# A change to a kernel

A Trainium2 kernel in Tile for eight cores. Each change is traced through the code before it is run; then its result is given, and at the end why.

## The inputs

From the reference program:

~~~python
D_MODEL = 1024
BATCH = 1
SEQ = 1024
DEPTH = 1
CHUNK = 64
CONV_WIDTH = 512
CONV_GROUPS = 8
CONV_TAPS = 3
N_HEADS = 8
HEAD_DIM = 64
ATTN_WIDTH = N_HEADS * HEAD_DIM
D_FF = 4 * D_MODEL
Q_BLOCK = 128
N_MOD = 6
EPS = 1e-6
IN_COLS = 3 * CONV_WIDTH + 3 * ATTN_WIDTH + 2 * D_MODEL
kernel_name = "hybrid_shortconv_stickbreaking_block"
_drawn_inputs = setup_float32
def setup_float32(seed: int = 0) -> dict:
    key = jax.random.key(0)
    ks = jax.random.split(key, 16)
    f32 = jnp.float32
    L, D = DEPTH, D_MODEL
    def nrm(k, shape, fan_in):
        return jax.random.normal(k, shape, f32) * (fan_in ** -0.5)
    def gain(k):
        return 1.0 + 0.05 * jax.random.normal(k, (L, D), f32)
    return {
        "x": jax.random.normal(ks[0], (BATCH, SEQ, D), f32),
        "c": jax.random.normal(ks[1], (BATCH, D), f32),
        "w_ada": nrm(ks[2], (L, D, N_MOD * D), D) * 0.5,
        "b_ada": 0.01 * jax.random.normal(ks[3], (L, N_MOD * D), f32),
        "g_pre_mix": gain(ks[4]),
        "g_post_mix": gain(ks[5]),
        "g_pre_mlp": gain(ks[6]),
        "g_post_mlp": gain(ks[7]),
        "w_in": nrm(ks[8], (L, D, IN_COLS), D),
        "conv_w": nrm(ks[9], (L, CONV_TAPS, CONV_WIDTH), CONV_TAPS),
        "w_proj_conv": nrm(ks[10], (L, CONV_WIDTH, D), CONV_WIDTH),
        "w_proj_attn": nrm(ks[11], (L, ATTN_WIDTH, D), ATTN_WIDTH),
        "w_out": nrm(ks[12], (L, D, D), D),
        "w_mlp_in": nrm(ks[13], (L, D, D_FF), D),
        "w_mlp_out": nrm(ks[14], (L, D_FF, D), D_FF),
    }
def setup_float32(seed=0):
    import zlib
    import numpy as np
    out = dict(_drawn_inputs(seed))
    spreads = {}
    factors = {'b_ada': 3.55, 'g_post_mlp': 2.777}
    for name, (base, spread) in spreads.items():
        noise = np.random.default_rng([zlib.crc32(name.encode()), seed]).standard_normal(out[name].shape)
        drawn = base * np.exp(spread * noise) if base else spread * noise
        out[name] = __import__('jax').numpy.asarray(drawn.astype(out[name].dtype))
    for name, factor in factors.items():
        out[name] = (out[name] * factor).astype(out[name].dtype)
    return out
def setup_inputs():
    return {k: jnp.asarray(v).astype(jnp.bfloat16) for k, v in setup_float32(0).items()}
~~~

## The kernel

This version passes the check below. Parts that the changes do not touch are left out, as marked.

~~~python
from contextlib import ExitStack
from concourse import mybir, bass
import concourse.tile as tile
from concourse.libnrt import PhysicalAddress, get_dma_mask_from_physical, logical_to_physical_core_id
ACT = mybir.ActivationFunctionType
ALU = mybir.AluOpType
AX = mybir.AxisListType
BF = mybir.dt.bfloat16
F32 = mybir.dt.float32
ET = mybir.EngineType
G8 = [list(range(8))]
SH = ("core_a", "core_b", "hbm")
EPS = 1e-6
NEG = 30000.0
def input_shard_spec():
    return {
        "x": (None, SH, None),
        "w_ada": (None, SH, None),
        "c": (None, SH),
        "conv_w": (None, None, SH),
        "w_mlp_in": (None, None, "hbm"),
        "w_mlp_out": (None, "hbm", None),
    }
def kernel(tc, ins, outs):
    nc = tc.nc
    x_in = ins["x"][0]
    out = outs[0][0]
    pid = nc.partition_id()
    es = ExitStack()
    with es:
        sb = es.enter_context(tc.sbuf_pool(name="sb", bufs=1))
        ps = es.enter_context(tc.psum_pool(name="ps", bufs=1))
        es1 = ExitStack()
        s1 = es1.enter_context(tc.sbuf_pool(name="s1", bufs=1))
        es.enter_context(tc.manual_schedule(engines={ET.PE, ET.Activation, ET.DVE, ET.Pool, ET.SP}))
        def mm_tile(name):
            return ps.tile([128, 512], F32, name=name, tag="mm", bufs=2)
        def zz_tile(name):
            return ps.tile([128, 512], F32, name=name, tag="zz", bufs=4)
        def tp_tile(name):
            return ps.tile([128, 8, 128], BF, name=name, tag="tp", bufs=1)
        def acc_tile(name):
            return ps.tile([128, 512], F32, name=name, tag="acc", bufs=1)
        def small(name, n=1, dt=F32):
            return sb.tile([128, n], dt, name=name)
        def slot(m):
            return 2 * (m % 4) + m // 4
        xr = s1.tile([128, 1024], BF, name="xr")
        nc.sync.dma_start(out=xr[:], in_=x_in)
        wada = s1.tile([128, 6144], BF, name="wada")
        wa_in = ins["w_ada"][0]
        cT = small("cT", 1, BF)
        nc.sync.dma_start(out=cT[:], in_=ins["c"][:, :].rearrange("b p -> p b"))
        nc.sync.dma_start(out=wada[:, 0:2048], in_=wa_in[:, 0:2048])
        epst = small("epst")
        nc.gpsimd.memset(epst[:], EPS)
        dsq = small("dsq")
        nc.scalar.activation(dsq[:], epst[:], ACT.Sqrt)
        ones = small("ones", 128, BF)
        nc.gpsimd.memset(ones[:], 1.0)
        cst = sb.tile([128, 512], BF, name="cst")
        ident = cst[:, 0:128]
        ntri = cst[:, 128:256]
        nones = cst[:, 256:384]
        maskb = cst[:, 384:512]
        nc.gpsimd.affine_select(ident, ones[:], [[-1, 128]], ALU.is_equal, 0.0, base=0, channel_multiplier=1)
        nc.gpsimd.memset(nones, -1.0)
        nc.gpsimd.affine_select(ntri, nones, [[-1, 128]], ALU.is_ge, 0.0, base=0, channel_multiplier=1)
        nc.gpsimd.memset(maskb, -NEG)
        nc.gpsimd.affine_select(maskb, maskb, [[-1, 128]], ALU.is_ge, 0.0, base=0, channel_multiplier=1)
        prm = s1.tile([128, 128], BF, name="prm")
        nc.vector.memset(prm[:], 0.0)
        prm2 = s1.tile([128, 128], BF, name="prm2")
        nc.vector.memset(prm2[:], 0.0)
        w_in = ins["w_in"][0]
        wraw = s1.tile([128, 8, 640], BF, name="wraw")
        gates = []
        def wcol(s):
            d = nc.sync.dma_start(out=wraw[:, :, 64 * s:64 * s + 64], in_=w_in[:, bass.ds(pid * 64 + 512 * s, 64)].rearrange("(k p) n -> p k n", p=128))
            while gates:
                after(d, gates.pop(), "gate")
        wcol(3)
        wcol(2)
        nc.sync.dma_start(out=prm[0:48, :], in_=ins["b_ada"][0].rearrange("(j p) -> j p", p=128))
        nc.sync.dma_start(out=prm[48:56, :], in_=ins["g_pre_mix"][0].rearrange("(j p) -> j p", p=128))
        wcol(4)
        nc.sync.dma_start(out=prm2[0:8, :], in_=ins["g_pre_mlp"][0].rearrange("(j p) -> j p", p=128))
        wcol(5)
        chain = []
        depth = [4]
        def hold():
            gates.append(nc.gpsimd.nop())
        def after(d, inst, why):
            tc.add_manual_dep(d.ins, inst.ins.name, mybir.DependencyInfo(mybir.DependencyClass.Sync, mybir.DependencyReason.DATA), reason=why)
        def bulk(dst, src):
            d = nc.sync.dma_start(out=dst, in_=src)
            while gates:
                after(d, gates.pop(), "gate")
            if len(chain) >= depth[0]:
                after(d, chain[-depth[0]], "throttle")
            chain.append(d)
        zcol = small("zcol", 128, BF)
        nc.vector.memset(zcol[:], 0.0)
        onesm = small("onesm", 128, BF)
        nc.gpsimd.memset(onesm[:], 1.0 / 128.0)
        eps2 = small("eps2")
        nc.gpsimd.memset(eps2[:], EPS * EPS)
        mgA = sb.tile([128, 9, 16], F32, name="mgA")
        mgB = sb.tile([128, 8, 32], F32, name="mgB")
        HK = [(0, 1), (1, 1), (2, 2), (4, 2), (6, 2)]
        hTq = [s1.tile([128, 8, n, 128], BF, name="hT%d" % k0) for k0, n in HK]
        def hk(k):
            i = max(i for i, (k0, n) in enumerate(HK) if k0 <= k)
            return hTq[i], k - HK[i][0]
        tG = [sb.tile([128, 8, 2, 64], BF, name="tG%d" % w) for w in range(2)]
        Ec = sb.tile([64, 8, 128], BF, name="Ec")
        Ea = sb.tile([64, 8, 128], BF, name="Ea")
        junk = s1.tile([128, 1024], BF, name="junk")
        ssh = small("ssh", 2)
        sse = small("sse")
        rsx = small("rsx")
        nc.scalar.activation(junk[:, 0:512], xr[:, 0:512], ACT.Square, scale=1.0 / 32.0, accum_out=ssh[:, 0:1])
        nc.vector.scalar_tensor_tensor(junk[:, 512:1024], xr[:, 512:1024], 1.0 / 1024.0, xr[:, 512:1024], ALU.mult, ALU.mult, accum_out=ssh[:, 1:2])
        nc.vector.tensor_scalar(sse[:], ssh[:, 1:2], EPS, None, ALU.add)
        nc.scalar.activation(rsx[:], ssh[:, 0:1], ACT.Sqrt, bias=sse[:])
        nc.vector.reciprocal(rsx[:], rsx[:])
        dg = small("dg", 128, BF)
        nc.vector.tensor_scalar(dg[:], ident, rsx[:], None, ALU.mult)
        def keep_warm(n, w=512):
            warm = acc_tile("warm")
            for _ in range(n):
                if w <= 128:
                    nc.tensor.matmul(warm[:, 0:w], lhsT=zcol[:], rhs=zcol[:, 0:w], start=True, stop=True)
                else:
                    nc.tensor.matmul(warm[:, 0:w], lhsT=ident, rhs=cst[:, 0:w], start=True, stop=True)
        keep_warm(22, 128)
        mpA = mm_tile("mpA")
        xrp = ps.tile([128, 8, 128], BF, name="xrp", tag="zz", bufs=4)
        xrT = sb.tile([128, 8, 128], BF, name="xrT")
        for k in range(8):
            nc.tensor.transpose(xrp[:, slot(k), :], xr[:, k * 128:(k + 1) * 128], ident)
        keep_warm(5, 128)
        xp = [zz_tile("xp") for _ in range(2)]
        xT = s1.tile([128, 8, 128], BF, name="xT")
        for j in range(16):
            nc.tensor.matmul(mpA[:, j:j + 1], lhsT=wada[:, j * 128:(j + 1) * 128], rhs=cT[:], start=True, stop=True)
        for k in range(8):
            nc.tensor.matmul(xp[k // 4][:, (k % 4) * 128:(k % 4 + 1) * 128], lhsT=xr[:, k * 128:(k + 1) * 128], rhs=dg[:], start=True, stop=True)
        msA = small("msA", 16)
        nc.vector.tensor_copy(msA[:], mpA[:, 0:16])
        def xevac(k0, n, eng):
            dst = xT[:, k0:k0 + n, :].rearrange("p k t -> p (k t)")
            src = xp[k0 // 4][:, (k0 % 4) * 128:(k0 % 4 + n) * 128]
            eng(dst, src)
        xevac(0, 1, nc.vector.tensor_copy)
        xevac(1, 1, nc.scalar.copy)
        xevac(2, 2, nc.vector.tensor_copy)
        xevac(4, 4, nc.scalar.copy)
        nc.scalar.copy(xrT[:], xrp[:])
        prmT_ps = mm_tile("prmT_ps")
        nc.tensor.matmul(prmT_ps[:, 0:128], lhsT=prm[:], rhs=ident, start=True, stop=True)
        prmT = small("prmT", 128)
        nc.vector.tensor_copy(prmT[:], prmT_ps[:, 0:128])
        nc.vector.tensor_copy(mgA[:, 8, 0:8], prmT_ps[:, 0:8])
        nc.vector.tensor_scalar(mgA[:, 8, 8:16], prmT_ps[:, 8:16], 1.0, None, ALU.add)
        cs = ExitStack()
        cc = cs.enter_context(tc.collective(replica_groups=G8, shared_outs=[mgA[:, 0:8, :]] + [t[:] for t in hTq] + [mgB[:], tG[0][:], tG[1][:], Ec[:], Ea[:]], sems=10))
        sA, sB, sAt, sGA, sGB = cc.sems[:5]
        sC = sB
        sX = cc.sems[5:10]
        iA = cc.remote_dma_broadcast_einops(mgA[:, 0:8, :], msA[:], remote_sem=sA, repeat="R p f -> S p R f")
        iX = [cc.remote_dma_broadcast_einops(hTq[i][:].rearrange("p r k t -> p r (k t)"), xT[:, k0:k0 + n, :].rearrange("p k t -> p (k t)"), remote_sem=sX[i], repeat="R p f -> S p R f") for i, (k0, n) in enumerate(HK)]
        hold()
        cc.wait_inc(sA, iA, acquire=[mgA[:, 0:8, :]])
        keep_warm(8)
        def mod_sum(mg, lo, n, nm):
            md = small("md" + nm, n)
            nc.vector.tensor_reduce(md[:], mg[:].rearrange("p r j -> p j r"), axis=AX.X, op=ALU.add)
            nc.vector.tensor_tensor(md[:], md[:], prmT[:, lo:lo + n], ALU.add)
            return md
        md1 = small("md1", 16)
        nc.vector.tensor_reduce(md1[:], mgA[:].rearrange("p r j -> p j r"), axis=AX.X, op=ALU.add)
        gs1 = small("gs1", 8)
        nc.vector.tensor_tensor(gs1[:], md1[:, 8:16], prmT[:, 48:56], ALU.mult)
        sh1 = small("sh1", 8, BF)
        for i in range(len(HK)):
            cc.wait_inc(sX[i], iX[i], acquire=[hTq[i][:]])
        wt = s1.tile([128, 8, 640], BF, name="wt")
        def wscale(k, lo, hi, act=False, pool=False):
            if act:
                nc.scalar.activation(wt[:, k, lo:hi], wraw[:, k, lo:hi], ACT.Copy, scale=gs1[:, k:k + 1])
            elif pool:
                nc.gpsimd.tensor_scalar(wt[:, k, lo:hi], wraw[:, k, lo:hi], gs1[:, k:k + 1], None, ALU.mult)
            else:
                nc.vector.tensor_scalar(wt[:, k, lo:hi], wraw[:, k, lo:hi], gs1[:, k:k + 1], None, ALU.mult)
        wscale(0, 128, 256)
        wscale(1, 128, 256)
        wscale(0, 256, 384, act=True)
        wscale(1, 256, 384, act=True)
        for k in range(2, 8):
            wscale(k, 128, 384, act=(k % 4 == 2))
        nc.vector.tensor_copy(sh1[:], md1[:, 0:8])
        dsp = small("dsp")
        nc.scalar.activation(dsp[:], epst[:], ACT.Softplus)
        wcol(0)
        wcol(1)
        nc.sync.dma_start(out=prm2[8:16, :], in_=ins["g_post_mix"][0].rearrange("(j p) -> j p", p=128))
        nc.sync.dma_start(out=prm2[16:24, :], in_=ins["g_post_mlp"][0].rearrange("(j p) -> j p", p=128))
        for i in range(2):
            nc.sync.dma_start(out=prm2[32:35, 64 * i:64 * i + 64], in_=ins["conv_w"][0])
        nc.sync.dma_start(out=wraw[:, :, 384:640], in_=w_in[:, bass.ds(pid * 256 + 3072, 256)].rearrange("(k p) n -> p k n", p=128))
        for q in range(4):
            bulk(wada[:, 2048 + 1024 * q:3072 + 1024 * q], wa_in[:, 2048 + 1024 * q:3072 + 1024 * q])
        wpc = sb.tile([128, 4, 1024], BF, name="wpc")
        wpa = sb.tile([128, 4, 1024], BF, name="wpa")
        wo = sb.tile([128, 8, 1024], BF, name="wo")
        for dst, nm in ((wpc, "w_proj_conv"), (wpa, "w_proj_attn")):
            for h in range(4):
                bulk(dst[:, h:h + 1, :], ins[nm][0][128 * h:128 * (h + 1), :].rearrange("(s p) n -> p s n", p=128))
        for h, n in [(0, 1), (1, 1), (2, 1), (3, 1), (4, 1), (5, 1), (6, 2)]:
            bulk(wo[:, h:h + n, :], ins["w_out"][0][128 * h:128 * (h + n), :].rearrange("(k p) n -> p k n", p=128))
        w1 = ins["w_mlp_in"][0]
        w2 = ins["w_mlp_out"][0]
        NG = 4
        wis, wos = [], []
        def load_group(g, pool, bufs):
            a = pool.tile([128, 8, 512], BF, name="wi", tag="w8", bufs=bufs)
            b = pool.tile([128, 4, 1024], BF, name="wmo", tag="w8", bufs=bufs)
            wis.append(a)
            wos.append(b)
            for h in range(4):
                bulk(a[:, 2 * h:2 * h + 2, :], w1[256 * h:256 * (h + 1), g * 512:(g + 1) * 512].rearrange("(k p) n -> p k n", p=128))
                yield
            for h in range(4):
                bulk(b[:, h:h + 1, :], w2[g * 512 + 128 * h:g * 512 + 128 * (h + 1), :].rearrange("(k p) n -> p k n", p=128))
                yield
        loads = [load_group(0, sb, 4), load_group(1, sb, 4)]
        def load(n):
            for _ in range(n):
                while loads and next(loads[0], "end") == "end":
                    loads.pop(0)
        load(6)
        bias = small("bias", 5)
        bq = small("bq")
        bg = small("bg", 2)
        def biasmm(gs):
            pb = acc_tile("pb")
            for g in gs:
                for k in range(8):
                    nc.tensor.matmul(pb[:, g:g + 1], lhsT=wraw[:, k, g * 128:(g + 1) * 128], rhs=sh1[:, k:k + 1], start=(k == 0), stop=(k == 7))
            for lo, hi in ((0, 1), (1, 3), (3, 5)):
                if lo in gs:
                    nc.vector.tensor_copy(bias[:, lo:hi], pb[:, lo:hi])
        def hx(k, c):
            t, i = hk(k)
            return t[:, 4 * c:4 * c + 4, i, :]
        def proj(p, g, c, ks):
            for k in ks:
                nc.tensor.matmul(p[:], lhsT=wt[:, k, g * 128:(g + 1) * 128], rhs=hx(k, c), start=(k == 0), stop=(k == 7))
        qT = s1.tile([128, 1024], BF, name="qT")
        nc.gpsimd.memset(qT[64:128, :], 0.0)
        kvT = s1.tile([128, 1024], BF, name="kvT")
        vN = s1.tile([128, 8, 128], BF, name="vN")
        nc.gpsimd.memset(vN[:, :, 64:128], 0.0)
        bS = s1.tile([128, 512], BF, name="bS")
        uS = s1.tile([128, 1024], BF, name="uS")
        vc = s1.tile([128, 514], BF, name="vc")
        nc.vector.memset(vc[0:64, 0:2], 0.0)
        H = [slice(0, 512), slice(512, 1024)]
        p1 = [None, None]
        p2 = [None, None]
        for c in range(2):
            mk = zz_tile if c == 0 else mm_tile
            p1[c], p2[c] = mk("p1"), mk("p2")
        for k in range(4):
            for c in range(2):
                proj(p1[c], 1, c, [k])
            for c in range(2):
                proj(p2[c], 2, c, [k])
        biasmm([1, 2])
        nc.vector.tensor_scalar(bq[:], bias[:, 1:2], 0.125, None, ALU.mult)
        for k in range(8):
            wscale(k, 0, 128, pool=True)
        for k in range(8):
            wscale(k, 384, 640, pool=True)
        def u_evac(c):
            nc.vector.tensor_scalar(uS[64:128, H[c]], p1[c][0:64, :], bias[0:64, 1:2], None, ALU.add)
        def kv_evac(c):
            nc.vector.tensor_scalar(kvT[:, H[c]], p2[c][:], bias[:, 2:3], None, ALU.add)
        for c in range(2):
            proj(p1[c], 1, c, range(4, 6))
            proj(p2[c], 2, c, range(4, 6))
        for c in range(2):
            proj(p1[c], 1, c, range(6, 8))
            nc.scalar.activation(qT[0:64, H[c]], p1[c][64:128, :], ACT.Identity, bias=bq[64:128, :], scale=0.125)
            proj(p2[c], 2, c, range(6, 8))
            kv_evac(c)
            if c == 0:
                u_evac(0)
        prmT2_ps = tp_tile("prmT2_ps")
        nc.tensor.transpose(prmT2_ps[:, 0, :], prm2[:], ident)
        prmT2 = small("prmT2", 128)
        oC = s1.tile([64, 1024], BF, name="oC")
        tg = [sb.tile([128, 8, 2, 64], BF, name="tg%d" % w) for w in range(2)]
# ... lines 305 to 308 left out
        def vN_make(c):
            vp = tp_tile("vp")
            for t in range(4 * c, 4 * c + 4):
                nc.tensor.transpose(vp[:, t, :], kvT[:, t * 128:(t + 1) * 128], ident)
            ts = slice(4 * c, 4 * c + 4)
            nc.vector.tensor_copy(vN[:, ts, 0:64], vp[:, ts, 64:128])
        mpBt = []
        mpj = list(range(32))
        def modb_mm(n):
            if not mpBt:
                mpBt.append(ps.tile([128, 512], F32, name="mpB", tag="tp", bufs=1))
            for _ in range(n):
                j = mpj.pop(0)
                nc.tensor.matmul(mpBt[0][:, j:j + 1], lhsT=wada[:, (16 + j) * 128:(17 + j) * 128], rhs=cT[:], start=True, stop=True)
        def f_modb():
            nc.vector.tensor_copy(msB[:], mpBt[0][:, 0:32])
            incs["B"] = cc.remote_dma_broadcast_einops(mgB[:], msB[:], remote_sem=sB, repeat="R p f -> S p R f")
            cc.wait_inc(sB, incs["B"] + incs["C"], acquire=[Ec[:], mgB[:]])
        p0 = [None, None]
        def f_p0(c, n):
            def run():
                if n == 0:
                    p0[c] = mm_tile("p0")
                proj(p0[c], 0, c, range(2 * n, 2 * n + 2))
            return run
        def p0_evac(c):
            P = slice(64 * c, 64 * c + 64)
            nc.vector.scalar_tensor_tensor(vc[P, 2:514], p0[c][64:128, :], bias[64:128, 0:1], uS[64:128, H[c]], ALU.add, ALU.mult)
            nc.vector.tensor_scalar(bS[P, :], p0[c][0:64, :], bias[0:64, 0:1], None, ALU.add)
        def conv_taps():
            nc.vector.tensor_copy(vc[64:128, 0:2], vc[0:64, 512:514])
            ya = s1.tile([128, 512], BF, name="ya")
            yb = s1.tile([128, 512], BF, name="yb")
            nc.vector.tensor_scalar(ya[:], vc[:, 2:514], prmT2[:, 34:35], None, ALU.mult)
            nc.vector.scalar_tensor_tensor(yb[:], vc[:, 1:513], prmT2[:, 33:34], ya[:], ALU.mult, ALU.add)
            nc.vector.scalar_tensor_tensor(ya[:], vc[:, 0:512], prmT2[:, 32:33], yb[:], ALU.mult, ALU.add)
            for c in range(2):
                P = slice(64 * c, 64 * c + 64)
                nc.vector.tensor_tensor(oC[:, H[c]], ya[P, :], bS[P, :], ALU.mult)
            incs["C"] = cc.remote_dma_broadcast_einops(Ec[:], oC[:].rearrange("p (s f) -> p s f", s=8), remote_sem=sC, rearrange="R p S f -> S p R f")
        def f_wg():
            biasmm([0, 3, 4])
            nc.vector.tensor_scalar(bg[:], bias[:, 3:5], 0.5, None, ALU.mult)
        pgs = {}
        def f_pg(w, j, n):
            def run():
                if n == 0:
                    pgs[w, j] = mm_tile("pg")
                for k in range(2 * n, 2 * n + 2):
                    t, i = hk(k)
                    nc.tensor.matmul(pgs[w, j][:], lhsT=wt[:, k, 384 + 128 * j:512 + 128 * j], rhs=t[:, :, i, 64 * w:64 * w + 64], start=(k == 0), stop=(k == 7))
                if n == 3:
                    tanhs.append((w, j))
                    if phase["exp"]:
                        flush_tanh()
            return run
        def flush_tanh():
            while tanhs:
                w, j = tanhs.pop(0)
                nc.scalar.activation(tg[w][:, :, j, :], pgs[w, j][:].rearrange("p (s t) -> p s t", s=8), ACT.Tanh, bias=bg[:, j:j + 1], scale=0.5)
        def gates_send(w):
            return cc.remote_dma_broadcast_einops(tG[w][:].rearrange("p r j t -> p r (j t)"), tg[w][:].rearrange("p s j t -> p s (j t)"), remote_sem=(sGA, sGB)[w], rearrange="R p S f -> S p R f")
        mods = []
        gs2 = small("gs2", 8)
        vcols = []
        def modvecs():
            md2 = mod_sum(mgB, 16, 32, "b")
            nc.vector.scalar_tensor_tensor(gs2[:], md2[:, 16:24], 1.0, prmT2[:, 0:8], ALU.add, ALU.mult)
            for lo, gcol, sc in ((0, 8, 0.5), (24, 16, 1.0)):
                v = small("v%d" % gcol, 8)
                nc.vector.scalar_tensor_tensor(v[:].rearrange("p (i h) -> p h i", h=2), md2[:, lo:lo + 8].rearrange("p (h i) -> p h i", h=2), sc, prmT2[:, gcol:gcol + 8].rearrange("p (h i) -> p h i", h=2), ALU.mult, ALU.mult)
                vcols.append(v)
            mods.append(md2)
        fillers = [f_p0(c, n) for c in range(2) for n in range(4)]
        fillers += [f_pg(w, j, n) for w in range(2) for j in range(2) for n in range(4)]
        def fill(n):
            for _ in range(n):
                if fillers:
                    fillers.pop(0)()
        sp, Ss, zs, ats, po = {}, {}, {}, {}, {}
        oS = s1.tile([64, 1024], BF, name="oS")
        def qlo(i, c):
            return max(0, 128 * (i - 4 * c))
        def zt(i, c):
            p = zz_tile("pz")
            lo = qlo(i, c)
            diag = i >= 4 * c
            nc.tensor.matmul(p[:, lo:512], lhsT=kvT[:, i * 128:(i + 1) * 128], rhs=qT[:, c * 512 + lo:(c + 1) * 512], start=True, stop=not diag)
            if diag:
                nc.tensor.matmul(p[:, lo:lo + 128], lhsT=ident, rhs=maskb, start=False, stop=True)
            s = s1.tile([128, 512], BF, name="sp", tag="sp", bufs=8)
            nc.scalar.activation(s[:, lo:512], p[:, lo:512], ACT.Softplus)
# ... lines 401 to 404 left out
            elif i < last - 1:
                S = s1.tile([128, 512], BF, name="S", tag="S", bufs=6)
                l1, l2 = qlo(i + 1, c), qlo(i + 2, c)
                if l2 > l1:
                    nc.vector.tensor_copy(S[:, l1:l2], sp[i + 1, c][:, l1:l2])
                nc.vector.tensor_tensor(S[:, l2:512], Ss[i + 1, c][:, l2:512], sp[i + 1, c][:, l2:512], ALU.add)
                Ss[i, c] = S
        def tri(i, c):
            p = zs[i, c]
            lo = qlo(i, c)
            last = 4 * c + 3
            nc.tensor.matmul(p[:, lo:512], lhsT=ntri, rhs=sp[i, c][:, lo:512], start=False, stop=(i == last), skip_group_check=True)
            if i < last:
                l1 = qlo(i + 1, c)
                nc.tensor.matmul(p[:, l1:512], lhsT=nones, rhs=Ss[i, c][:, l1:512], start=False, stop=True, skip_group_check=True)
            a = s1.tile([128, 512], BF, name="aT", tag="aT", bufs=4)
            nc.scalar.activation(a[:, lo:512], p[:, lo:512], ACT.Exp)
            ats[i, c] = a
        def av(i, c):
            lo = qlo(i, c)
            if i == 4 * c + 3:
                po[c] = acc_tile("po")
            nc.tensor.matmul(po[c][:, lo:512], lhsT=vN[:, i, :], rhs=ats[i, c][:, lo:512], start=(i == 4 * c + 3), stop=(i == 0), skip_group_check=True)
            if i == 0:
                nc.vector.tensor_copy(oS[:, H[c]], po[c][0:64, :])
# ... lines 430 to 432 left out
        def exp_on(on):
            phase["exp"] = on
            if on:
                flush_tanh()
# ... lines 437 to 448 left out
        fill(2)
        for n, (t, u) in enumerate(zip(P1, P2)):
            av(*t)
            zt(*u)
# ... lines 453 to 458 left out
        fill(2)
        for n, (t, u) in enumerate(zip(P2, P3)):
            modb_mm(4)
            av(*t)
# ... lines 463 to 466 left out
        for t in P3[:2]:
            tri(*t)
        exp_on(True)
        for t in P3[2:]:
            tri(*t)
        fill(4)
        modvecs()
        Ec2 = sb.tile([128, 4, 128], BF, name="Ec2")
        Ea2 = sb.tile([128, 4, 128], BF, name="Ea2")
        def pair_sum(e2, e):
            ev = e[:].rearrange("p (s two) f -> p s two f", two=2)
            for h in range(2):
                nc.vector.tensor_copy(e2[64 * h:64 * h + 64], ev[:, :, h, :])
        pair_sum(Ec2, Ec)
        for t in P3:
            av(*t)
        iAt = cc.remote_dma_broadcast_einops(Ea[:], oS[:].rearrange("p (s f) -> p s f", s=8), remote_sem=sAt, rearrange="R p S f -> S p R f")
        iGA = gates_send(0)
        hold()
        load(100)
        shx = sb.tile([128, 8, 64], BF, name="shx")
        gsx = sb.tile([128, 8, 64], BF, name="gsx")
        nc.gpsimd.tensor_copy(shx[:].rearrange("p (i h) t -> p i h t", h=2), mods[0][:, 8:16].rearrange("p (h i) -> p i h", h=2).unsqueeze(3).to_broadcast([128, 4, 2, 64]))
        nc.gpsimd.tensor_copy(gsx[:].rearrange("p (i h) t -> p i h t", h=2), gs2[:].rearrange("p (h i) -> p i h", h=2).unsqueeze(3).to_broadcast([128, 4, 2, 64]))
        cc.wait_inc(sGA, iGA, acquire=[tG[0][:]])
        cc.wait_inc(sAt, iAt, acquire=[Ea[:]])
        def wk(name, dt=F32, n=512):
            return sb.tile([128, n], dt, name=name, tag=name, bufs=1)
        def m3(ap):
            return ap.rearrange("p (m t) -> p m t", t=64)
        def colb(v, lo, n):
            return v[:, lo:lo + n].unsqueeze(2).to_broadcast([128, n, 64])
        def rowb(v, n):
            return v[:, 0:64].unsqueeze(1).to_broadcast([128, n, 64])
        def ymm(E, wgt, w):
            p = zz_tile("py")
            for m in range(8):
                for q in range(4):
                    nc.tensor.matmul(p[:, m * 64:(m + 1) * 64], lhsT=wgt[:, q, m * 128:(m + 1) * 128], rhs=E[:, q, 64 * w:64 * w + 64], start=(q == 0), stop=(q == 3))
            return p
        def gate(w, i):
            return tG[w][:, 4 * i:4 * i + 4, :, :].rearrange("p r j t -> p (r j) t")
        m1, mT, pm, sqA, sqX, um, st, x1T, gx, h2T, sd, es_, e4, Ds = ({} for _ in range(14))
        HH = [slice(0, 256), slice(256, 512)]
        def merge_c(w, p):
            m1[w] = wk("m1", BF)
            nc.vector.scalar_tensor_tensor(m3(m1[w][:]), gate(w, 0), 1.0, m3(p[:]), ALU.add, ALU.mult)
        def merge_a(w, p):
            m2 = wk("m2", BF)
            mT[w] = wk("mT", BF)
            for h in range(2):
                nc.vector.scalar_tensor_tensor(m3(m2[:, HH[h]]), gate(w, 1)[:, 4 * h:4 * h + 4, :], 1.0, m3(p[:, HH[h]]), ALU.add, ALU.mult)
            for h in range(2):
                nc.vector.tensor_tensor(mT[w][:, HH[h]], m1[w][:, HH[h]], m2[:, HH[h]], ALU.add)
        def wout(w):
            pm[w] = [zz_tile("pm"), zz_tile("pm")]
            for m in (0, 4, 1, 5, 2, 6, 3, 7):
                for k in range(8):
                    s_ = slot(m)
                    nc.tensor.matmul(pm[w][s_ // 4][:, (s_ % 4) * 64:(s_ % 4 + 1) * 64], lhsT=wo[:, k, m * 128:(m + 1) * 128], rhs=mT[w][:, k * 64:(k + 1) * 64], start=(k == 0), stop=(k == 7))
        def c1(w):
            sqA[w] = wk("sqA%d" % w, BF)
            um[w] = wk("um", BF)
            for h in range(2):
                nc.scalar.activation(sqA[w][:, HH[h]], pm[w][h][:, 0:256], ACT.Square, scale=0.5 / 32.0)
                nc.vector.tensor_tensor(m3(um[w][:, HH[h]]), m3(pm[w][h][:, 0:256]), colb(vcols[0], 4 * h, 4), ALU.mult)
        def stat(w, q, extra=None, hook=None):
            st[w] = acc_tile("st")
            for m in range(8):
                if hook is not None and m % 4 == 0:
                    hook(m // 4)
                nc.tensor.matmul(st[w][:, 0:64], lhsT=ones[:], rhs=q[:, m * 64:(m + 1) * 64], start=(m == 0), stop=(m == 7 and extra is None))
            if extra is not None:
                nc.tensor.matmul(st[w][:, 0:64], lhsT=onesm[:], rhs=extra[:], start=False, stop=True)
        def dup(t):
            return t[:].rearrange("p (two t) -> p two t", two=2)
        def stdup(w):
            return st[w][:, 0:64].unsqueeze(1).to_broadcast([128, 2, 64])
        def c3a(w):
            sd[w] = small("sd%d" % w, 128, BF)
            es_[w] = small("es%d" % w, 64, BF)
            nc.scalar.activation(dup(sd[w]), stdup(w), ACT.Sqrt, bias=epst[:])
            nc.scalar.activation(es_[w][:], st[w][:, 0:64], ACT.Identity, bias=eps2[:], scale=EPS)
        def c3(w):
            t = wk("xs", BF)
            x1T[w] = wk("x1T%d" % w, BF)
            sqX[w] = wk("sqX%d" % w, BF)
            for h in range(2):
                nc.vector.tensor_tensor(m3(t[:, HH[h]]), xrT[:, 4 * h:4 * h + 4, 64 * w:64 * w + 64], rowb(sd[w], 4), ALU.mult)
            for h in range(2):
                nc.vector.tensor_tensor(m3(x1T[w][:, HH[h]]), m3(t[:, HH[h]]), m3(um[w][:, HH[h]]), ALU.add)
                nc.scalar.activation(sqX[w][:, HH[h]], x1T[w][:, HH[h]], ACT.Square, scale=1.0 / 32.0)
        def c3g(w):
            gx[w] = wk("gx", BF)
            nc.vector.tensor_tensor(m3(gx[w][:]), m3(x1T[w][:]), gsx[:], ALU.mult)
        def c5(w):
            D = small("D%d" % w, 128, BF)
            Ds[w] = D
            nc.scalar.activation(dup(D), stdup(w), ACT.Sqrt)
            t = wk("xs", BF)
            h2T[w] = wk("h2T%d" % w, BF)
            for h in range(2):
                nc.vector.tensor_tensor(m3(t[:, HH[h]]), shx[:, 4 * h:4 * h + 4, :], rowb(D, 4), ALU.mult)
            for h in range(2):
                nc.vector.tensor_tensor(m3(h2T[w][:, HH[h]]), m3(t[:, HH[h]]), m3(gx[w][:, HH[h]]), ALU.add)
        def sqrt_table():
            nc.scalar.activation(dsq[:], epst[:], ACT.Sqrt)
        x1n = [sb.tile([128, 512], BF, name="x1n%d" % w) for w in range(2)]
        nat = {}
        def natural(w):
            nat[w] = tp_tile("tx")
            def hook(h):
                if h == 0:
                    for i in range(4):
                        nc.tensor.transpose(nat[w][:, i, :], x1T[w][:, i * 128:(i + 1) * 128], ident)
            return hook
        def natural_evac(w):
            stn = acc_tile("stn")
            for i, v in enumerate((sd[w], Ds[w])):
                nc.tensor.matmul(stn[:, i:i + 1], lhsT=v[:], rhs=onesm[:, 0:1], start=True, stop=True)
            sn = small("sn%d" % w, 2)
            e4[w] = small("e4%d" % w)
            nc.vector.reciprocal(sn[:, 0:1], stn[:, 0:1])
            nc.vector.tensor_copy(sn[:, 1:2], stn[:, 1:2])
            nc.vector.tensor_tensor(sn[:, 1:2], sn[:, 1:2], sn[:, 1:2], ALU.mult)
            nc.vector.scalar_tensor_tensor(e4[w][:], sn[:, 1:2], EPS, sn[:, 1:2], ALU.mult, ALU.mult)
            nc.scalar.activation(x1n[w][:], nat[w][:, 0:4, :].rearrange("p m t -> p (m t)"), ACT.Copy, scale=sn[:, 0:1])
# ... lines 594 to 606 left out
        pyaB = ymm(Ea2, wpa, 1)
        cc.wait_inc(sGB, iGB, acquire=[tG[1][:]])
        cs.close()
        es1.close()
        s2 = es.enter_context(tc.sbuf_pool(name="s2", bufs=1, reuse_waits="tile"))
        load(100)
        loads.extend(load_group(g, s2, 4) for g in range(2, NG))
        load(100)
        fin = [s2.tile([128, 8, 512], BF, name="fin%d" % i) for i in range(2)]
        h2P = [s2.tile([128, 512], BF, name="h2P%d" % i) for i in range(2)]
        FR = [s2.tile([128, 512], BF, name="FR%d" % i) for i in range(2)]
        FS = [s2.tile([128, 512], BF, name="FS%d" % i) for i in range(2)]
        cf = es.enter_context(tc.collective(replica_groups=G8, shared_outs=[f[:] for f in h2P + FR + fin], sems=10))
        def pair_inc():
            incs_ = set()
            for r in range(8):
                a_ = logical_to_physical_core_id(r, 0, trn_type="TRN2")
                b_ = logical_to_physical_core_id(r ^ 1, 0, trn_type="TRN2")
                incs_.add(bin(get_dma_mask_from_physical(a_, b_)).count("1"))
            assert len(incs_) == 1
            return incs_.pop()
        def pair_send(dst, src, sem):
            for arm in tc.SwitchCoreId([ET.Pool], n=256):
                me = arm.logical % 8
                mate = logical_to_physical_core_id(arm.logical - me + (me ^ 1), arm.pa.node_id, trn_type="TRN2")
                tgt = PhysicalAddress.from_phys(mate)
                cf.remote_dma(dst[:], src[:], remote_sem=sem, pid=tgt.pnc, routing_id=tgt.rid, dma_engine_mask=get_dma_mask_from_physical(arm.pa.phys, tgt.phys))
        def pair_wait(dst, sem):
            cf.wait_inc(sem, pair_inc(), acquire=[dst[:]])
        c3a(0)
        merge_c(1, pycB)
        c3(0)
        PTM = (5, 3)
# ... lines 640 to 649 left out
        def hsrc(w):
            return {"a": h2T, "b": h2T, "p": h2P, "q": h2P}[w]["apbq".index(w) // 2]
        def mlp_in(g, w):
            p = zz_tile("pff")
            for j in range(4):
                for k in range(8):
                    nc.tensor.matmul(p[:, j * 64:(j + 1) * 64], lhsT=wis[g][:, k, j * 128:(j + 1) * 128], rhs=hsrc(w)[:, slot(k) * 64:(slot(k) + 1) * 64], start=(k == 0), stop=(k == 7))
            rl = s2.tile([128, 256], BF, name="rl", tag="rl", bufs=2)
            nc.scalar.activation(rl[:], p[:, 0:256], ACT.Relu)
            f = s2.tile([128, 256], BF, name="ff", tag="ff", bufs=5)
            nc.vector.tensor_tensor(f[:], rl[:], rl[:], ALU.mult)
            ffs[g, w] = f
        def ptc(w, m):
            m = slot(m)
            if w in "pq":
                return pT[w][0][:, m * 64:(m + 1) * 64]
            b, i = (0, m) if m < PTM[0] else (1, m - PTM[0])
            return pT[w][b][:, i * 64:(i + 1) * 64]
        def mlp_out(g, w):
            f = ffs[g, w]
            firsts = (0,) if w in "pq" else (0, PTM[0])
            for m in (0, 4, 1, 5, 2, 6, 3, 7):
                for j in range(4):
                    nc.tensor.matmul(ptc(w, m), lhsT=wos[g][:, j, m * 128:(m + 1) * 128], rhs=f[:, j * 64:(j + 1) * 64], start=(g == 0 and j == 0 and slot(m) in firsts), stop=(g == NG - 1 and j == 3), skip_group_check=True)
        def partial_send(w):
            i = "pq".index(w)
            p = pT.pop(w)[0]
            nc.vector.tensor_copy(FS[i][:, 0:256], p[:, 0:256])
            nc.scalar.copy(FS[i][:, 256:512], p[:, 256:512])
            pair_send(FR[i], FS[i], cf.sems[2 + i])
        def inject(w):
            i = "ab".index(w)
            pair_wait(FR[i], cf.sems[2 + i])
            n = 64 * PTM[0]
            nc.tensor.matmul(pT[w][0][:, 0:n], lhsT=ident, rhs=FR[i][:, 0:n], start=False, stop=True, skip_group_check=True)
            nc.tensor.matmul(pT[w][1][:, 0:512 - n], lhsT=ident, rhs=FR[i][:, n:512], start=False, stop=True, skip_group_check=True)
# ... lines 686 to 689 left out
        def inject_dve():
            pair_wait(FR[0], cf.sems[2])
            n = 64 * PTM[0]
            sm_ = s2.tile([128, 512], BF, name="sumA")
            nc.vector.tensor_tensor(sm_[:, 0:n], pT["a"][0][:, 0:n], FR[0][:, 0:n], ALU.add)
            nc.vector.tensor_tensor(sm_[:, n:512], pT["a"][1][:, 0:512 - n], FR[0][:, n:512], ALU.add)
            summed.append(sm_)
        def tail_evac(w):
            sqT[w] = s2.tile([128, 9, 64], BF, name="sqT", tag="sqT", bufs=2)
            oU[w] = s2.tile([128, 8, 64], BF, name="oU", tag="oU", bufs=2)
            R = (slice(0, PTM[0]), slice(PTM[0], 8))
            def src(b):
                if w == 0:
                    return summed[0][:].rearrange("p (m t) -> p m t", t=64)[:, R[b], :]
                return pT["ab"[w]][b][:, 0:64 * PTM[b]].rearrange("p (m t) -> p m t", t=64)
            def sq_(b):
                nc.scalar.activation(sqT[w][:, R[b], :], src(b), ACT.Square, scale=1.0 / 32.0)
            def ou_(b):
                nc.vector.tensor_tensor(oU[w][:, R[b], :], src(b), vcols[1][:, R[b]].unsqueeze(2).to_broadcast([128, PTM[b], 64]), ALU.mult)
# ... lines 709 to 713 left out
        def tail_send(w):
            st = acc_tile("st")
            tpt = tp_tile("tpt")
            def tr(i):
                nc.tensor.transpose(tpt[:, i, :], oU[w][:, 2 * i:2 * i + 2, :].rearrange("p s t -> p (s t)"), ident)
            def sm(s_, n):
                nc.tensor.matmul(st[:, 0:1], lhsT=sqT[w][:, s_:s_ + 2, :].rearrange("p s t -> p (s t)"), rhs=ones[:, 0:1], start=(n == 0), stop=(n == 7))
# ... lines 721 to 729 left out
            Q = [slice(0, 256), slice(256, 512)]
# ... lines 731 to 735 left out
            W = slice(64 * w, 64 * w + 64)
            HP = [slice(0, 64), slice(64, 128)]
            for arm in tc.SwitchCoreId([ET.Pool, ET.SP], n=256):
# ... lines 739 to 743 left out
                if me == 0:
# ... lines 745 to 747 left out
                    for i, (q, h) in enumerate(pcs):
                        cf.wait_inc(cf.sems[s0 + i], inc, acquire=[f[HP[h], first:8, q]])
                        nc.sync.dma_start(out=outr[W, first:8, 512 * h + q.start:512 * h + q.stop], in_=f[HP[h], first:8, q])
                else:
                    for i, (q, h) in enumerate(pcs):
                        cf.remote_dma(f[HP[h], me, q], f[HP[h], 0, q], remote_sem=cf.sems[s0 + i], pid=tgt.pnc, routing_id=tgt.rid, dma_engine_mask=mask)
        A, B = 0, 1
        def stats1():
            stat(1, sqA[1])
            c3a(1)
            c3(1)
            c3g(1)
        def stats2():
            stat(1, sqX[1], es_[1], natural(1))
            c5(1)
            pair_send(h2P[1], h2T[1], cf.sems[1])
        def evac_a():
            tail_evac(A)
            for f in fin:
                nc.vector.memset(f[:, 0, 0:2], 0.0)
        ops = {
            "s1": stats1,
            "s2": stats2,
            "n1": lambda: natural_evac(1),
            "wp": lambda: pair_wait(h2P[0], cf.sems[0]),
            "wq": lambda: pair_wait(h2P[1], cf.sems[1]),
            "sp": lambda: partial_send("p"),
            "sq": lambda: partial_send("q"),
# ... lines 776 to 795 left out
~~~

## The check

Each version is built for the chip and then run in the instruction-level simulator with its race detector on. The run must end, and the outputs must be finite and agree with the reference within bounds. A version can fail by a data race, a semaphore race, a deadlock, NaN or inf, wrong values, a read of memory that it has not written, or a refusal by the build. The simulator fills memory that was never written with NaN and refuses most reads of bytes that still belong to an earlier tile. Tile gives a tile its slot at its first write; tiles of one tag take their slots in the order in which the code first writes them, while other ready work may be reordered; a deadlock over slots is found when the kernel is built. The race detector takes semaphore waits and drains, with what follows from them, as order. Queue order serves between TensorE's matmuls and transposes, except in the row-tile case below; on another engine it does not order a compute instruction's write after an earlier compute instruction's read, whatever the distance. It also counts as data races, when nothing orders them, two engines on one PSUM bank and 32-partition quadrant, reads included; two matmuls from different row tiles of one tiling mode into one bank and quadrant; and two Pool instructions in which different Q7 cores both read or both write the same 16 partitions, the cores being counted from each operand's start partition. A wait on an engine's compute instruction covers its earlier compute instructions. Most reads of SBUF or PSUM bytes last written under another tensor's name are refused, padding included.

## Change 1, to the kernel above

~~~diff
--- before.py
+++ after.py
@@ -51,7 +51,16 @@
         wa_in = ins["w_ada"][0]
         cT = small("cT", 1, BF)
         nc.sync.dma_start(out=cT[:], in_=ins["c"][:, :].rearrange("b p -> p b"))
-        nc.sync.dma_start(out=wada[:, 0:2048], in_=wa_in[:, 0:2048])
+        nc.sync.dma_start(out=wada[:, 1024:2048], in_=wa_in[:, 1024:2048])
+        w_in = ins["w_in"][0]
+        wraw = s1.tile([128, 8, 640], BF, name="wraw")
+        gates = []
+        def wcol(s, eng=None):
+            d = (eng or nc.sync).dma_start(out=wraw[:, :, 64 * s:64 * s + 64], in_=w_in[:, bass.ds(pid * 64 + 512 * s, 64)].rearrange("(k p) n -> p k n", p=128))
+            while gates:
+                after(d, gates.pop(), "gate")
+        wcol(3, nc.scalar)
+        wcol(2, nc.scalar)
         epst = small("epst")
         nc.gpsimd.memset(epst[:], EPS)
         dsq = small("dsq")
@@ -72,15 +81,6 @@
         nc.vector.memset(prm[:], 0.0)
         prm2 = s1.tile([128, 128], BF, name="prm2")
         nc.vector.memset(prm2[:], 0.0)
-        w_in = ins["w_in"][0]
-        wraw = s1.tile([128, 8, 640], BF, name="wraw")
-        gates = []
-        def wcol(s):
-            d = nc.sync.dma_start(out=wraw[:, :, 64 * s:64 * s + 64], in_=w_in[:, bass.ds(pid * 64 + 512 * s, 64)].rearrange("(k p) n -> p k n", p=128))
-            while gates:
-                after(d, gates.pop(), "gate")
-        wcol(3)
-        wcol(2)
         nc.sync.dma_start(out=prm[0:48, :], in_=ins["b_ada"][0].rearrange("(j p) -> j p", p=128))
         nc.sync.dma_start(out=prm[48:56, :], in_=ins["g_pre_mix"][0].rearrange("(j p) -> j p", p=128))
         wcol(4)
@@ -105,9 +105,10 @@
         nc.gpsimd.memset(onesm[:], 1.0 / 128.0)
         eps2 = small("eps2")
         nc.gpsimd.memset(eps2[:], EPS * EPS)
-        mgA = sb.tile([128, 9, 16], F32, name="mgA")
+        mgA = sb.tile([128, 9, 8], F32, name="mgA")
+        mgS = sb.tile([128, 9, 8], F32, name="mgS")
         mgB = sb.tile([128, 8, 32], F32, name="mgB")
-        HK = [(0, 1), (1, 1), (2, 2), (4, 2), (6, 2)]
+        HK = [(0, 1), (1, 1), (2, 1), (3, 1), (4, 2), (6, 2)]
         hTq = [s1.tile([128, 8, n, 128], BF, name="hT%d" % k0) for k0, n in HK]
         def hk(k):
             i = max(i for i, (k0, n) in enumerate(HK) if k0 <= k)
@@ -124,8 +125,9 @@
         nc.vector.tensor_scalar(sse[:], ssh[:, 1:2], EPS, None, ALU.add)
         nc.scalar.activation(rsx[:], ssh[:, 0:1], ACT.Sqrt, bias=sse[:])
         nc.vector.reciprocal(rsx[:], rsx[:])
+        mpA = mm_tile("mpA")
+        msA = small("msA", 16)
         dg = small("dg", 128, BF)
-        nc.vector.tensor_scalar(dg[:], ident, rsx[:], None, ALU.mult)
         def keep_warm(n, w=512):
             warm = acc_tile("warm")
             for _ in range(n):
@@ -134,20 +136,19 @@
                 else:
                     nc.tensor.matmul(warm[:, 0:w], lhsT=ident, rhs=cst[:, 0:w], start=True, stop=True)
         keep_warm(22, 128)
-        mpA = mm_tile("mpA")
         xrp = ps.tile([128, 8, 128], BF, name="xrp", tag="zz", bufs=4)
         xrT = sb.tile([128, 8, 128], BF, name="xrT")
         for k in range(8):
             nc.tensor.transpose(xrp[:, slot(k), :], xr[:, k * 128:(k + 1) * 128], ident)
-        keep_warm(5, 128)
+        for j in range(8, 16):
+            nc.tensor.matmul(mpA[:, j:j + 1], lhsT=wada[:, j * 128:(j + 1) * 128], rhs=cT[:], start=True, stop=True)
+        nc.vector.tensor_scalar(dg[:], ident, rsx[:], None, ALU.mult)
+        nc.vector.tensor_copy(msA[:, 8:16], mpA[:, 8:16])
+        keep_warm(3, 128)
         xp = [zz_tile("xp") for _ in range(2)]
         xT = s1.tile([128, 8, 128], BF, name="xT")
-        for j in range(16):
-            nc.tensor.matmul(mpA[:, j:j + 1], lhsT=wada[:, j * 128:(j + 1) * 128], rhs=cT[:], start=True, stop=True)
         for k in range(8):
             nc.tensor.matmul(xp[k // 4][:, (k % 4) * 128:(k % 4 + 1) * 128], lhsT=xr[:, k * 128:(k + 1) * 128], rhs=dg[:], start=True, stop=True)
-        msA = small("msA", 16)
-        nc.vector.tensor_copy(msA[:], mpA[:, 0:16])
         def xevac(k0, n, eng):
             dst = xT[:, k0:k0 + n, :].rearrange("p k t -> p (k t)")
             src = xp[k0 // 4][:, (k0 % 4) * 128:(k0 % 4 + n) * 128]
@@ -161,16 +162,25 @@
         nc.tensor.matmul(prmT_ps[:, 0:128], lhsT=prm[:], rhs=ident, start=True, stop=True)
         prmT = small("prmT", 128)
         nc.vector.tensor_copy(prmT[:], prmT_ps[:, 0:128])
-        nc.vector.tensor_copy(mgA[:, 8, 0:8], prmT_ps[:, 0:8])
-        nc.vector.tensor_scalar(mgA[:, 8, 8:16], prmT_ps[:, 8:16], 1.0, None, ALU.add)
+        nc.vector.tensor_scalar(mgA[:, 8, :], prmT_ps[:, 8:16], 1.0, None, ALU.add)
+        nc.vector.tensor_copy(mgS[:, 8, :], prmT_ps[:, 0:8])
         cs = ExitStack()
-        cc = cs.enter_context(tc.collective(replica_groups=G8, shared_outs=[mgA[:, 0:8, :]] + [t[:] for t in hTq] + [mgB[:], tG[0][:], tG[1][:], Ec[:], Ea[:]], sems=10))
-        sA, sB, sAt, sGA, sGB = cc.sems[:5]
+        cc = cs.enter_context(tc.collective(replica_groups=G8, shared_outs=[mgA[:, 0:8, :], mgS[:, 0:8, :]] + [t[:] for t in hTq] + [mgB[:], tG[0][:], tG[1][:], Ec[:], Ea[:]], sems=12))
+        sA, sB, sAt, sGA, sGB, sS = cc.sems[:6]
         sC = sB
-        sX = cc.sems[5:10]
-        iA = cc.remote_dma_broadcast_einops(mgA[:, 0:8, :], msA[:], remote_sem=sA, repeat="R p f -> S p R f")
-        iX = [cc.remote_dma_broadcast_einops(hTq[i][:].rearrange("p r k t -> p r (k t)"), xT[:, k0:k0 + n, :].rearrange("p k t -> p (k t)"), remote_sem=sX[i], repeat="R p f -> S p R f") for i, (k0, n) in enumerate(HK)]
+        sX = cc.sems[6:12]
+        iA = cc.remote_dma_broadcast_einops(mgA[:, 0:8, :], msA[:, 8:16], remote_sem=sA, repeat="R p f -> S p R f")
+        iX = []
+        def xsend(i):
+            k0, n = HK[i]
+            iX.append(cc.remote_dma_broadcast_einops(hTq[i][:].rearrange("p r k t -> p r (k t)"), xT[:, k0:k0 + n, :].rearrange("p k t -> p (k t)"), remote_sem=sX[i], repeat="R p f -> S p R f"))
+        xsend(0)
+        xsend(1)
         hold()
+        wsh = nc.sync.dma_start(out=wada[:, 0:1024], in_=wa_in[:, 0:1024])
+        after(wsh, gates.pop(), "gate")
+        for i in range(2, 5):
+            xsend(i)
         cc.wait_inc(sA, iA, acquire=[mgA[:, 0:8, :]])
         keep_warm(8)
         def mod_sum(mg, lo, n, nm):
@@ -178,13 +188,28 @@
             nc.vector.tensor_reduce(md[:], mg[:].rearrange("p r j -> p j r"), axis=AX.X, op=ALU.add)
             nc.vector.tensor_tensor(md[:], md[:], prmT[:, lo:lo + n], ALU.add)
             return md
-        md1 = small("md1", 16)
+        md1 = small("md1", 8)
         nc.vector.tensor_reduce(md1[:], mgA[:].rearrange("p r j -> p j r"), axis=AX.X, op=ALU.add)
         gs1 = small("gs1", 8)
-        nc.vector.tensor_tensor(gs1[:], md1[:, 8:16], prmT[:, 48:56], ALU.mult)
+        nc.vector.tensor_tensor(gs1[:], md1[:], prmT[:, 48:56], ALU.mult)
         sh1 = small("sh1", 8, BF)
-        for i in range(len(HK)):
+        mdS = small("mdS", 8)
+        for i in range(3):
             cc.wait_inc(sX[i], iX[i], acquire=[hTq[i][:]])
+        def shift_send():
+            for j in range(8):
+                nc.tensor.matmul(mpA[:, j:j + 1], lhsT=wada[:, j * 128:(j + 1) * 128], rhs=cT[:], start=True, stop=True)
+            nc.vector.tensor_copy(msA[:, 0:8], mpA[:, 0:8])
+            iS = cc.remote_dma_broadcast_einops(mgS[:, 0:8, :], msA[:, 0:8], remote_sem=sS, repeat="R p f -> S p R f")
+            xsend(5)
+            hold()
+            for i in range(3, 5):
+                cc.wait_inc(sX[i], iX[i], acquire=[hTq[i][:]])
+            cc.wait_inc(sS, iS, acquire=[mgS[:, 0:8, :]])
+            cc.wait_inc(sX[5], iX[5], acquire=[hTq[5][:]])
+            nc.vector.tensor_reduce(mdS[:], mgS[:].rearrange("p r j -> p j r"), axis=AX.X, op=ALU.add)
+            nc.vector.tensor_copy(sh1[:], mdS[:])
+            late_loads()
         wt = s1.tile([128, 8, 640], BF, name="wt")
         def wscale(k, lo, hi, act=False, pool=False):
             if act:
@@ -199,30 +224,16 @@
         wscale(1, 256, 384, act=True)
         for k in range(2, 8):
             wscale(k, 128, 384, act=(k % 4 == 2))
-        nc.vector.tensor_copy(sh1[:], md1[:, 0:8])
         dsp = small("dsp")
         nc.scalar.activation(dsp[:], epst[:], ACT.Softplus)
-        wcol(0)
-        wcol(1)
-        nc.sync.dma_start(out=prm2[8:16, :], in_=ins["g_post_mix"][0].rearrange("(j p) -> j p", p=128))
-        nc.sync.dma_start(out=prm2[16:24, :], in_=ins["g_post_mlp"][0].rearrange("(j p) -> j p", p=128))
-        for i in range(2):
-            nc.sync.dma_start(out=prm2[32:35, 64 * i:64 * i + 64], in_=ins["conv_w"][0])
-        nc.sync.dma_start(out=wraw[:, :, 384:640], in_=w_in[:, bass.ds(pid * 256 + 3072, 256)].rearrange("(k p) n -> p k n", p=128))
-        for q in range(4):
-            bulk(wada[:, 2048 + 1024 * q:3072 + 1024 * q], wa_in[:, 2048 + 1024 * q:3072 + 1024 * q])
         wpc = sb.tile([128, 4, 1024], BF, name="wpc")
         wpa = sb.tile([128, 4, 1024], BF, name="wpa")
         wo = sb.tile([128, 8, 1024], BF, name="wo")
-        for dst, nm in ((wpc, "w_proj_conv"), (wpa, "w_proj_attn")):
-            for h in range(4):
-                bulk(dst[:, h:h + 1, :], ins[nm][0][128 * h:128 * (h + 1), :].rearrange("(s p) n -> p s n", p=128))
-        for h, n in [(0, 1), (1, 1), (2, 1), (3, 1), (4, 1), (5, 1), (6, 2)]:
-            bulk(wo[:, h:h + n, :], ins["w_out"][0][128 * h:128 * (h + n), :].rearrange("(k p) n -> p k n", p=128))
         w1 = ins["w_mlp_in"][0]
         w2 = ins["w_mlp_out"][0]
         NG = 4
         wis, wos = [], []
+        loads = []
         def load_group(g, pool, bufs):
             a = pool.tile([128, 8, 512], BF, name="wi", tag="w8", bufs=bufs)
             b = pool.tile([128, 4, 1024], BF, name="wmo", tag="w8", bufs=bufs)
@@ -234,12 +245,27 @@
             for h in range(4):
                 bulk(b[:, h:h + 1, :], w2[g * 512 + 128 * h:g * 512 + 128 * (h + 1), :].rearrange("(k p) n -> p k n", p=128))
                 yield
-        loads = [load_group(0, sb, 4), load_group(1, sb, 4)]
         def load(n):
             for _ in range(n):
                 while loads and next(loads[0], "end") == "end":
                     loads.pop(0)
-        load(6)
+        def late_loads():
+            wcol(0)
+            wcol(1)
+            nc.sync.dma_start(out=prm2[8:16, :], in_=ins["g_post_mix"][0].rearrange("(j p) -> j p", p=128))
+            nc.sync.dma_start(out=prm2[16:24, :], in_=ins["g_post_mlp"][0].rearrange("(j p) -> j p", p=128))
+            for i in range(2):
+                nc.sync.dma_start(out=prm2[32:35, 64 * i:64 * i + 64], in_=ins["conv_w"][0])
+            nc.sync.dma_start(out=wraw[:, :, 384:640], in_=w_in[:, bass.ds(pid * 256 + 3072, 256)].rearrange("(k p) n -> p k n", p=128))
+            for q in range(4):
+                bulk(wada[:, 2048 + 1024 * q:3072 + 1024 * q], wa_in[:, 2048 + 1024 * q:3072 + 1024 * q])
+            for dst, nm in ((wpc, "w_proj_conv"), (wpa, "w_proj_attn")):
+                for h in range(4):
+                    bulk(dst[:, h:h + 1, :], ins[nm][0][128 * h:128 * (h + 1), :].rearrange("(s p) n -> p s n", p=128))
+            for h, n in [(0, 1), (1, 1), (2, 1), (3, 1), (4, 1), (5, 1), (6, 2)]:
+                bulk(wo[:, h:h + n, :], ins["w_out"][0][128 * h:128 * (h + n), :].rearrange("(k p) n -> p k n", p=128))
+            loads.extend([load_group(0, sb, 4), load_group(1, sb, 4)])
+            load(6)
         bias = small("bias", 5)
         bq = small("bq")
         bg = small("bg", 2)
@@ -277,8 +303,8 @@
                 proj(p1[c], 1, c, [k])
             for c in range(2):
                 proj(p2[c], 2, c, [k])
-        biasmm([1, 2])
-        nc.vector.tensor_scalar(bq[:], bias[:, 1:2], 0.125, None, ALU.mult)
+            if k == 2:
+                shift_send()
         for k in range(8):
             wscale(k, 0, 128, pool=True)
         for k in range(8):
@@ -290,6 +316,8 @@
         for c in range(2):
             proj(p1[c], 1, c, range(4, 6))
             proj(p2[c], 2, c, range(4, 6))
+        biasmm([1, 2])
+        nc.vector.tensor_scalar(bq[:], bias[:, 1:2], 0.125, None, ALU.mult)
         for c in range(2):
             proj(p1[c], 1, c, range(6, 8))
             nc.scalar.activation(qT[0:64, H[c]], p1[c][64:128, :], ACT.Identity, bias=bq[64:128, :], scale=0.125)
~~~

### Trace

**Step 1. Hunks in order.**
- The first `wada` load shrinks to columns 1024:2048. `wcol` gains an `eng` argument, moves up, and columns 3 and 2 are loaded from `nc.scalar`.
- The old `wcol` definition and calls are removed.
- `mgA` becomes [128, 9, 8]; `mgS` [128, 9, 8] is new; `HK` has six entries.
- `mpA` (tag "mm", bufs=2) and `msA` are created earlier. `mpA` columns 8:16 are computed before the `dg` transposition matmuls and copied to `msA[:, 8:16]`; one `keep_warm` changes from 5 to 3.
- `mgA[:, 8, :]` and `mgS[:, 8, :]` are filled from `prmT_ps`. The collective has 12 semaphores, with `sS` and six `sX`. Sends become `xsend(i)`; `wsh` loads `wada[:, 0:1024]` behind a gate.
- `md1` has 8 columns. `shift_send` computes `mpA` columns 0:8, broadcasts them, waits, and builds `sh1`.
- The bulk loads move into `late_loads`; `loads` starts empty.
- `shift_send()` is called in the projection loop at `k == 2`; `biasmm([1, 2])` moves behind k = 4, 5.

**Step 2. Is `wcol` callable before `after` and `hold` exist?** Its body calls `after` only in `while gates:`, and `gates = []` is created just above. For `wcol(3, nc.scalar)` and `wcol(2, nc.scalar)` the list is empty, so the name is never looked up. The Trainium skill's DMA page allows plain copies from the ACT queue. The destination is `wraw[:, :, 192:256]` and `wraw[:, :, 128:192]`, disjoint regions. The source offset `pid * 64` is now needed on the Activation engine; `pid = nc.partition_id()` names no engine, and nothing printed denies that use. This stays a small open point.

**Step 3. Shapes and semaphores of the split.** `cc.sems[:6]` unpacks into six names, and `cc.sems[6:12]` gives six `sX`, one per `HK` entry; 12 are requested. `msA[:, 8:16]` is [128, 8] and is sent to `mgA[:, 0:8, :]`, [128, 8, 8]. Row 8 comes from `prmT_ps[:, 8:16]` plus 1.0. The reduction gives eight values, and `gs1` uses `md1[:]` with eight columns of `prmT`. `mgS` row 8 holds `prmT_ps[:, 0:8]`, so `mdS` is the old `md1[:, 0:8]`. The arithmetic agrees.

**Step 4. Gates.** The first `hold()` appends one nop, and `after(wsh, gates.pop(), "gate")` takes it; by then `after` is defined. The nop is on Pool behind `xsend(0)` and `xsend(1)`. The second `hold()` is inside `shift_send`; its nop is taken by `wcol(0)` in `late_loads`. No gate is left dangling. `depth` and `chain` are defined before `bulk` runs.

**Step 5. Arrival of `hTq`.** `hk(k)` gives tiles 0, 1, 2, 3, 4, 4, 5, 5 for k = 0..7. Waits 0..2 come ahead of the loop, covering k = 0, 1, 2. Waits 3 and 4, then `sS`, then 5 are written in `shift_send`, after the k = 2 projections and before k = 3. Sends 0..4 are issued before, and send 5 in `shift_send` before its wait. Each wait stands behind its own send.

**Step 6. Reads of moved loads.** `late_loads` is written at k == 2. `wscale(k, 0, 128, pool=True)` and `wscale(k, 384, 640, pool=True)` come after the loop, `prm2` is transposed later still, and `sh1` is written in `shift_send` before the moved `biasmm([1, 2])`. `bq` is written before the `qT` activation that reads it. Nothing is read before its writer.

**Step 7. The "mm" slots.** Does the long life of `mpA` fit two buffers? The tag has `bufs=2`. First writes in code order:
- `mpA`: by the matmuls `for j in range(8, 16)`.
- `prmT_ps`: by `lhsT=prm[:], rhs=ident`.
- `p1[1]`: `mk = zz_tile if c == 0 else mm_tile`, so c = 1 uses "mm". First written at k = 0.
- `p2[1]`: likewise, at k = 0.

In the old code `mpA` was finished by `nc.vector.tensor_copy(msA[:], mpA[:, 0:16])`, long before the projections. Now `shift_send` contains `nc.tensor.matmul(mpA[:, j:j + 1], ...)` for j = 0..7 and `nc.vector.tensor_copy(msA[:, 0:8], mpA[:, 0:8])`. A tile's slot is released only after all its accessors, so `mpA` keeps its slot until that copy.

**Step 8. The loop by hand.** Say `mpA` holds slot 0 and `prmT_ps` slot 1.
- k = 0, `proj(p1[0], 1, 0, [0])`: tag "zz", no matter here.
- k = 0, `proj(p1[1], 1, 1, [0])`: takes slot 1 once the three DVE reads of `prmT_ps` are done. `p1[1]` then lives until the k = 6, 7 work and its evacuation.
- k = 0, `proj(p2[0], 2, 0, [0])`: "zz".
- k = 0, `proj(p2[1], 2, 1, [0])`: needs a third live "mm" slot. Slot 1 belongs to `p1[1]`, slot 0 to `mpA`.
- k = 1 and k = 2: not reached on TensorE.
- After k = 2: `shift_send` would issue the `mpA` matmuls, whose copy frees slot 0.
- k = 3 and later likewise stand behind it.

So the first matmul of `p2[1]` waits for the release of `mpA`, and that release waits for TensorE matmuls queued behind `p2[1]`. That is a cycle.

**Step 9. Can an order break it?** Could the `mpA` matmuls for columns 0:8 be issued earlier? Their data, `wada[:, 0:1024]` and `cT`, do not depend on the projections, so a free scheduler could hoist them. But the kernel enters `tc.manual_schedule(engines={ET.PE, ...})`, which names TensorE and, by its name, keeps the written order there. Freeing `p1[1]` first is no way out: its accumulation ends at k = 7, also behind `p2[1]`. A different slot assignment changes nothing, as three tiles are live over two buffers.

**Step 10. Remaining places.** "zz": `xrp`, two `xp`, then `p1[0]`, `p2[0]` over four slots; the earlier three are released by evacuations before the loop, so no cycle. "acc": `warm` tiles and then `pb` from the moved `biasmm`, whose copies free it before `po`; that closes. PSUM sharing of `mpA` columns 8:16 read by DVE and columns 0:8 written by TensorE is far apart, and Tile tracks it within the tile. `mgA` and `mgS` together take the size of the old `mgA`, so space barely moves.

**Step 11. Weighing.** The only fault found is the slot cycle of tag "mm": `mpA`, `p1[1]` and `p2[1]` all live with `bufs=2`. In written TensorE order it is met on every schedule, already while the kernel is built, ahead of any race or value. The remaining doubt is whether the builder could hoist the column 0:8 matmuls. A deadlock is forecast.

Verdict before the run: it deadlocks (chance of passing: 8 in 100).

### Result

The version deadlocked.

~~~text
concourse.bass_interp.DeadlockException: Deadlock detected!
Tile p2_303 (needed by I-307, InstMatmult from kernel.py::285) is waiting for a slot of tag 'mm' of pool 'ps' (bufs=2); all of that tag's slots are held by mpA_170, p1_302.
If the tiles on a line above must be live at the same time, raise bufs= for their tag or give some of them another tag.
Core 0, ins I-308, InstMatmult from kernel.py::285 deadlocked waiting for instruction I-307, InstMatmult from kernel.py::285 to start in instruction I-308
Core 0, ins I-309, InstMatmult from kernel.py::285 deadlocked waiting for instruction I-308, InstMatmult from kernel.py::285 to start in instruction I-309
Core 0, ins I-314, InstMatmult from kernel.py::285 deadlocked waiting for instruction I-310, InstMatmult from kernels/tile_own_d
~~~

## Trying a fix

Steps 7 and 8 found it: `p2_303`, at I-307, is `p2[1]`, third live tile of tag 'mm' beside `mpA_170` and `p1_302` (`p1[1]`). The repair must end `mpA` before the loop; raising bufs would exceed eight banks, so `shift_send` takes the idle "acc" bank.

~~~diff
--- before.py
+++ after.py
@@ -198,7 +198,8 @@
             cc.wait_inc(sX[i], iX[i], acquire=[hTq[i][:]])
         def shift_send():
+            mpS = acc_tile("mpS")
             for j in range(8):
-                nc.tensor.matmul(mpA[:, j:j + 1], lhsT=wada[:, j * 128:(j + 1) * 128], rhs=cT[:], start=True, stop=True)
-            nc.vector.tensor_copy(msA[:, 0:8], mpA[:, 0:8])
+                nc.tensor.matmul(mpS[:, j:j + 1], lhsT=wada[:, j * 128:(j + 1) * 128], rhs=cT[:], start=True, stop=True)
+            nc.vector.tensor_copy(msA[:, 0:8], mpS[:, 0:8])
             iS = cc.remote_dma_broadcast_einops(mgS[:, 0:8, :], msA[:, 0:8], remote_sem=sS, repeat="R p f -> S p R f")
             xsend(5)
~~~

`mpA` now ends at the copy of columns 8:16, so `p1[1]` and `p2[1]` find both "mm" slots. In tag "acc", `mpS` follows the last `warm` and is freed by its copy before `pb`; the PSUM total stays at eight banks. What remains open is what the deadlock hid: the twelve semaphores, the Activation-queue loads and the later sends. The printed order of these closes, so a pass is likely. Chance of passing: 80 in 100.

The patched version passed the check.

The run confirms that `mpS` in tag "acc" closes the slot cycle and that nothing hidden behind it fails the check; the patched version was not run on a chip. The patch cures the fault and keeps the change. "The repair must end `mpA` before the loop" is too strong: a third "zz" slot, free of `p1[0]` and `p2[0]`, would likely have done for `p2[1]`.

## Why change 1 failed

The deciding rule is Tile's: a tile holds its slot until all its accessors are done, so a late write and copy keep a PSUM tile alive over everything first written in between. Before the change, `nc.vector.tensor_copy(msA[:], mpA[:, 0:16])` was the last use of `mpA` and stood ahead of the projections.

On a chip. The build stops while the instructions are being ordered, so no program exists and nothing reaches a chip.

The trace in hindsight. The forecast was right, and by the true cause: steps 7 and 8 counted the live tiles and named the waiting one, and both hold. Step 9's doubt, whether the column 0:8 matmuls could be hoisted, is settled: they were not. Its reading of `manual_schedule` rested on the name. Step 2's open point, `pid` on the Activation queue, is settled for the check by the patched version, which keeps those lines.

To carry over. When a change moves part of a tile's writes and reads to a later place, count the live tiles of its tag, those first written in between included, against `bufs`, and see whether the releasing instructions sit behind a waiting one, in an engine's order or through what they depend on.
